# A change to a kernel

A Trainium2 kernel in Tile for eight cores. Each change is traced through the code before it is run; then its result is given, and at the end why.

## The inputs

From the reference program:

~~~python
D_MODEL = 1024
BATCH = 1
SEQ = 1024
DEPTH = 1
GRID_W = 64
CTX_LEN = 256
N_HEADS = 8
N_KV_HEADS = 2
HEAD_DIM = 128
Q_PER_KV = N_HEADS // N_KV_HEADS
ATTN_WIDTH = N_HEADS * HEAD_DIM
KV_WIDTH = N_KV_HEADS * HEAD_DIM
WINDOW = 128
BLOCK = 128
ROPE_THETA = 10000.0
D_RNN = D_MODEL
N_LRU_BLOCKS = 16
LRU_BLOCK = D_RNN // N_LRU_BLOCKS
LRU_C = 8.0
LRU_CONV_W = 4
LRU_CONV_LEFT = 2
N_DIRS = 2
D_FF = 3 * D_MODEL
FFN_CONV_W = 3
N_MOD = 6
EPS = 1e-6
NEG_INF = -1e30
IN_SPLITS = (D_RNN, D_RNN, ATTN_WIDTH, KV_WIDTH, KV_WIDTH, D_MODEL, D_MODEL)
D_IN = sum(IN_SPLITS)
kernel_name = 'hybrid_rglru_swa_convffn_prefix_dit'
_drawn_inputs = setup_float32
def setup_float32(seed: int = 0) -> dict:
    key = jax.random.key(0)
    ks = jax.random.split(key, 32)
    def nrm(k, shape, scale):
        return jax.random.normal(k, shape, jnp.float32) * scale
    u = jax.random.uniform(ks[14], (DEPTH, N_DIRS, D_RNN), jnp.float32, 0.9, 0.999)
    a0 = u ** (1.0 / LRU_C)
    return {
        'x': nrm(ks[0], (BATCH, SEQ, D_MODEL), 1.0),
        'c': nrm(ks[1], (BATCH, D_MODEL), 1.0),
        'ctx': nrm(ks[2], (BATCH, CTX_LEN, D_MODEL), 1.0),
        'c_ctx': nrm(ks[3], (D_MODEL,), 1.0),
        'w_mod': nrm(ks[4], (DEPTH, D_MODEL, N_MOD * D_MODEL), 0.5 * D_MODEL ** -0.5),
        'b_mod': nrm(ks[5], (DEPTH, N_MOD * D_MODEL), 0.02),
        'norm1_w': 1.0 + nrm(ks[6], (DEPTH, D_MODEL), 0.02),
        'w_in': nrm(ks[7], (DEPTH, D_MODEL, D_IN), D_MODEL ** -0.5),
        'lru_conv_w': nrm(ks[8], (DEPTH, LRU_CONV_W, D_RNN), LRU_CONV_W ** -0.5),
        'lru_conv_b': nrm(ks[9], (DEPTH, D_RNN), 0.02),
        'gate_a_w': nrm(ks[10], (DEPTH, N_DIRS, N_LRU_BLOCKS, LRU_BLOCK, LRU_BLOCK), LRU_BLOCK ** -0.5),
        'gate_a_b': nrm(ks[11], (DEPTH, N_DIRS, D_RNN), 0.02),
        'gate_x_w': nrm(ks[12], (DEPTH, N_DIRS, N_LRU_BLOCKS, LRU_BLOCK, LRU_BLOCK), LRU_BLOCK ** -0.5),
        'gate_x_b': nrm(ks[13], (DEPTH, N_DIRS, D_RNN), 0.02),
        'lru_lambda': jnp.log(a0) - jnp.log1p(-a0),
        'sink_logit': nrm(ks[15], (DEPTH, N_HEADS), 0.5),
        'w_o_rnn': nrm(ks[16], (DEPTH, D_RNN, D_MODEL), D_RNN ** -0.5),
        'w_o_attn': nrm(ks[17], (DEPTH, ATTN_WIDTH, D_MODEL), ATTN_WIDTH ** -0.5),
        'w_out': nrm(ks[18], (DEPTH, D_MODEL, D_MODEL), D_MODEL ** -0.5),
        'norm2_w': 1.0 + nrm(ks[19], (DEPTH, D_MODEL), 0.02),
        'w_up': nrm(ks[20], (DEPTH, D_MODEL, 2 * D_FF), D_MODEL ** -0.5),
        'ffn_conv_w': nrm(ks[21], (DEPTH, FFN_CONV_W, 2 * D_FF), FFN_CONV_W ** -0.5),
        'ffn_conv_b': nrm(ks[22], (DEPTH, 2 * D_FF), 0.02),
        'w_down': nrm(ks[23], (DEPTH, D_FF, D_MODEL), D_FF ** -0.5),
        'final_norm_w': 1.0 + nrm(ks[24], (D_MODEL,), 0.02),
    }
def setup_float32(seed=0):
    import zlib
    import numpy as np
    out = dict(_drawn_inputs(seed))
    spreads = {}
    factors = {'ctx': 2.918,
     'norm1_w': 6.571,
     'gate_a_b': 21.744,
     'gate_x_b': 8.0,
     'sink_logit': 8.0,
     'norm2_w': 8.0,
     'ffn_conv_b': 8.0,
     'final_norm_w': 8.028}
    for name, (base, spread) in spreads.items():
        noise = np.random.default_rng([zlib.crc32(name.encode()), seed]).standard_normal(out[name].shape)
        drawn = base * np.exp(spread * noise) if base else spread * noise
        out[name] = __import__('jax').numpy.asarray(drawn.astype(out[name].dtype))
    for name, factor in factors.items():
        out[name] = (out[name] * factor).astype(out[name].dtype)
    return out
def setup_inputs():
    return {k: jnp.asarray(v).astype(jnp.bfloat16) for k, v in setup_float32(0).items()}
~~~

## The kernel

This version passes the check below. Parts that the changes do not touch are left out, as marked.

~~~python
import numpy as np
import concourse.bass as bass
from concourse import mybir
from concourse.libnrt import PhysicalAddress, get_dma_mask_from_physical, logical_to_physical_core_id
BF = mybir.dt.bfloat16
F32 = mybir.dt.float32
OP = mybir.AluOpType
AF = mybir.ActivationFunctionType
AX = mybir.AxisListType
CORES = ("core_a", "core_b", "hbm")
GROUPS = [list(range(8))]
NEG = -1e30
EPS = 1e-6
def input_shard_spec():
    return {
        "x": (None, CORES, None),
        "ctx": (None, CORES, None),
        "c": (None, CORES),
        "c_ctx": (CORES,),
        "w_mod": (None, CORES, None),
        "lru_conv_w": (None, None, CORES),
        "lru_conv_b": (None, CORES),
# ... lines 23 to 29 left out
def _consts():
# ... lines 31 to 48 left out
    cs = np.zeros((2, 128, 64))
    for k, full in enumerate((cos, sin)):
        cs[k, 0:64, 0:16] = full[0:64, ::64]
        cs[k, 64:128] = full[64:128, 0:64]
    return np.concatenate([ident, perm, mprev, mnext, cs[0], cs[1], cos, sin], axis=1)
def _bc(ap, n):
    dims = [list(d) for d in ap.ap]
    return bass.AP(tensor=ap.tensor, offset=ap.offset, ap=[dims[0], [0, n]] + dims[1:])
def kernel(tc, ins, outs):
    nc = tc.nc
    from ml_dtypes import bfloat16
    cst_d = nc.inline_tensor(_consts().astype(bfloat16), name="cst")
    E = mybir.EngineType
    with (
        tc.sbuf_pool(name="base", bufs=1) as base,
        tc.psum_pool(name="ps", bufs=2) as ps,
        tc.manual_schedule(engines={E.PE, E.Activation, E.DVE, E.SP, E.Pool}),
    ):
        _body(tc, nc, ins, outs, cst_d, base, ps)
def _body(tc, nc, ins, outs, cst_d, base, ps):
    V, S, G, T = nc.vector, nc.scalar, nc.gpsimd, nc.tensor
    dma = nc.sync.dma_start
    sc_q = float(128 ** -0.5)
    SYNC = mybir.DependencyInfo(mybir.DependencyClass.Sync, mybir.DependencyReason.DATA)
    def after(d, inst):
        tc.add_manual_dep(d.ins, inst.ins.name, SYNC, reason="pace the load")
        return d
    def carve(ap):
        return ap.rearrange("p (a b) -> p a b", a=8)
    def mm(nm="mm"):
        return ps.tile([128, 512], F32, name=nm, tag="mm", bufs=4)
    def big(nm="S"):
        return ps.tile([128, 1024], F32, name=nm, tag="S", bufs=2)
    def send(cc, sem, d, s, **pat):
        inc = cc.remote_dma_broadcast_einops(d, s, remote_sem=cc.sems[sem], **pat)
        cc.wait_inc(cc.sems[sem], inc, acquire=[d])
    AG = dict(repeat="R p f -> S p R f")
    A2A = dict(rearrange="R p S f -> S p R f")
    cst = base.tile([128, 640], BF, name="cst_sb")
    rope = base.tile([128, 2, 1024], BF, name="rope")
# ... lines 89 to 91 left out
    csO = base.tile([128, 2, 128], BF, name="csO")
    hxT = base.tile([128, 8, 1280], BF, name="hxT")
    xg_ = base.tile([128, 10240], BF, name="xg", tag="xg")
    xg = xg_[:, 0:8192].rearrange("p (j r f) -> p j r f", j=4, r=8)
    xgc = xg_[:, 8192:10240].rearrange("p (r f) -> p r f", r=8)
    xo = base.tile([128, 1024], BF, name="xo")
    xoT = base.tile([128, 8, 128], BF, name="xoT")
    w5 = base.tile([128, 5, 8, 128], BF, name="w5", tag="w5")
    wkv = base.tile([128, 8, 512], BF, name="wkv")
    wor = base.tile([128, 8, 1024], BF, name="wor", tag="wor")
    woa = base.tile([128, 8, 1024], BF, name="woa", tag="woa")
    wup = base.tile([128, 8, 2, 384], BF, name="wup")
    wmod2 = base.tile([128, 4096], BF, name="wmod2")
    fnA = base.tile([128, 512], BF, name="fnA")
    prA = base.tile([128, 56], F32, name="prA")
    prB = base.tile([128, 11], F32, name="prB")
    prC = base.tile([128, 32], F32, name="prC")
    mod1 = base.tile([128, 16, 2], F32, name="mod1")
    mod2 = base.tile([128, 32], F32, name="mod2")
    s1 = base.tile([128, 8, 2], F32, name="s1")
    s2 = base.tile([128, 8], F32, name="s2")
    g1h = base.tile([128, 8], F32, name="g1h")
    onesb = base.tile([128, 128], BF, name="onesb")
    onec = base.tile([128, 1], F32, name="onec")
    epsc = base.tile([128, 1], F32, name="epsc")
    dum = base.tile([128, 1], F32, name="dum")
    sinkb = base.tile([128, 1], BF, name="sinkb")
    c1 = base.tile([128, 2], F32, name="c1")
    nc1 = base.tile([128, 2], F32, name="nc1")
    gb_h = base.tile([128, 4], F32, name="gb_h")
    cdiag = base.tile([128, 4, 128], BF, name="cdiag")
    gw = base.tile([128, 4, 128], BF, name="gw")
    sh2b = base.tile([128, 8], BF, name="sh2b")
    prowB = base.tile([11, 128], BF, name="prowB")
    prowC = base.tile([32, 128], BF, name="prowC")
    p2s = base.tile([128, 32], F32, name="p2s")
    p2g = base.tile([128, 8, 32], F32, name="p2g")
    sil = base.tile([128, 2], BF, name="sil")
    negB = base.tile([128, 6], F32, name="negB")
    bup = base.tile([128, 6], F32, name="bup")
    early_cm = tc.sbuf_pool(name="early", bufs=1)
    early = early_cm.__enter__()
    cc2 = early.tile([128, 2], BF, name="cc2")
    wmod1 = early.tile([128, 2048], BF, name="wmod1")
    cx = early.tile([32, 1024], BF, name="cx")
    prowA = early.tile([56, 128], BF, name="prowA")
    w_in = ins["w_in"]
    dma(out=xo[:], in_=ins["x"][0])
    S.dma_start(out=cc2[:, 0:1], in_=ins["c"][:, :].rearrange("a b -> b a"))
    S.dma_start(out=cc2[:, 1:2], in_=ins["c_ctx"][:].unsqueeze(1))
# ... lines 142 to 145 left out
    def load_w(slot, off):
        return dma(out=w5[:, slot], in_=w_in[0, :, bass.ds(off, 128)].rearrange("(k p) c -> p k c", p=128))
    load_w(0, pid * 128)
    dma(out=prowA[0:8, :], in_=ins["norm1_w"][0].rearrange("(k p) -> k p", p=128))
# ... lines 150 to 159 left out
    th = early.tile([128, 2], F32, name="th")
    junk = early.tile([128, 1024], BF, name="junk")
    junk2 = early.tile([32, 1024], BF, name="junk2")
    ssq = early.tile([128, 2], F32, name="ssq")
    rstd = early.tile([128, 2], F32, name="rstd")
    S.activation(dum[:], onec[:], AF.Exp)
    V.tensor_scalar(th[:], cc2[:], -80.0, None, OP.max)
    S.activation(th[:], th[:], AF.Exp, scale=-1.0)
    S.activation(dum[:], onec[:], AF.Sqrt)
    V.scalar_tensor_tensor(junk[:], xo[:], 1.0, xo[:], OP.mult, OP.mult, accum_out=ssq[:, 0:1])
    V.tensor_scalar(th[:], th[:], 1.0, None, OP.add)
    V.reciprocal(th[:], th[:])
    V.tensor_tensor(sil[:], th[:], cc2[:], OP.mult)
    S.activation(rstd[:, 0:1], ssq[:, 0:1], AF.Sqrt, scale=1.0 / 1024, bias=epsc[:])
    S.activation(junk2[:], cx[:], AF.Square, accum_out=ssq[0:32, 1:2])
    S.activation(rstd[0:32, 1:2], ssq[0:32, 1:2], AF.Sqrt, scale=1.0 / 1024, bias=epsc[0:32, :])
    pm1 = mm("pm1")
    for ct in range(16):
        T.matmul(pm1[:, 2 * ct:2 * ct + 2], wmod1[:, 128 * ct:128 * ct + 128], sil[:], start=True, stop=True)
    p1s = early.tile([128, 32], F32, name="p1s")
    p1g = early.tile([128, 8, 32], F32, name="p1g")
    dgx = early.tile([128, 128], BF, name="dgx")
    dgc = early.tile([32, 32], BF, name="dgc")
# ... lines 183 to 185 left out
    front = tc.collective(replica_groups=GROUPS, shared_outs=[p1g[:], xg_[:]], sems=6)
    cc = front.__enter__()
    send(cc, 0, p1g[:], p1s[:], **AG)
    xs = early.tile([128, 8, 128], BF, name="xs")
    xsc = early.tile([128, 8, 32], BF, name="xsc")
    for j in range(4):
# ... lines 192 to 198 left out
        else:
            S.copy(dst, p[:, 0:256])
    V.reciprocal(rstd[0:32, 1:2], rstd[0:32, 1:2])
    V.tensor_scalar(dgc[:], ident[0:32, 0:32], rstd[0:32, 1:2], None, OP.mult)
    pxc = big("pxc")
    for k in range(8):
        T.matmul(pxc[:, 32 * k:32 * k + 32], cx[:, 128 * k:128 * k + 128], dgc[:], start=True, stop=True)
    S.copy(xsc[:].rearrange("p k f -> p (k f)"), pxc[:, 0:256])
    def send_x(j):
        send(cc, 1 + j, xg[:, j], xs[:, 2 * j:2 * j + 2, :].rearrange("p k f -> p (k f)"), **AG)
    send_x(0)
    send_x(1)
    send(cc, 5, xgc, xsc[:].rearrange("p k f -> p (k f)"), **AG)
    send_x(2)
    send_x(3)
    front.__exit__(None, None, None)
    def spread_table(k):
        small = cst[:, 512 + 64 * k:576 + 64 * k]
        lo, hi = small[0:64, 0:16], small[64:128, :]
        G.tensor_copy(rope[0:64, k, :].rearrange("p (a b) -> p a b", a=16),
                      bass.AP(tensor=lo.tensor, offset=lo.offset, ap=[list(lo.ap[0]), [1, 16], [0, 64]]))
        G.tensor_copy(rope[64:128, k, :].rearrange("p (a b) -> p a b", a=16),
                      bass.AP(tensor=hi.tensor, offset=hi.offset, ap=[list(hi.ap[0]), [0, 16], [1, 64]]))
# ... lines 222 to 243 left out
    for h in range(2):
        dma(out=wup[:, :, h, :],
            in_=ins["w_up"][0, :, bass.ds(pid * 384 + 3072 * h, 384)].rearrange("(k p) c -> p k c", p=128))
    for h in range(2):
# ... lines 248 to 258 left out
    for k in range(8):
        T.transpose(pxb[:, 128 * k:128 * k + 128], xo[:, 128 * k:128 * k + 128], ident)
    S.copy(xoT[:].rearrange("p k q -> p (k q)"), pxb)
    ptB = mm("ptB")
    T.transpose(ptB[:].bitcast(BF)[:, 0:11], prowB[:, :], ident[0:11, 0:11])
# ... lines 264 to 267 left out
    def mod_x(k):
        j, kk = k // 2, k % 2
        V.tensor_scalar(hxT[:, k, 0:1024].rearrange("p (r t) -> p r t", r=8), xg[:, j, :, 128 * kk:128 * kk + 128],
                        s1[:, k, 0:1], mod1[:, k, 0:1], OP.mult, OP.add)
        for c_ in range(2):
            T.matmul(prx[:, 512 * c_:512 * c_ + 512], w5[:, 0, k, :], hxT[:, k, 512 * c_:512 * c_ + 512],
                     start=(k == 0), stop=(k == 7))
    def mod_c(k, on_act=False):
        dst, src = hxT[:, k, 1024:1280].rearrange("p (r t) -> p r t", r=8), xgc[:, :, 32 * k:32 * k + 32]
        if on_act:
            S.activation(dst, src, AF.Identity, scale=s1[:, k, 1:2], bias=mod1[:, k, 1:2])
        else:
            V.tensor_scalar(dst, src, s1[:, k, 1:2], mod1[:, k, 1:2], OP.mult, OP.add)
        T.matmul(prc[:, 0:256], w5[:, 0, k, :], hxT[:, k, 1024:1280], start=(k == 0), stop=(k == 7))
# ... lines 282 to 286 left out
    t_a = early.tile([128, 2], F32, name="t_a")
    t_b = early.tile([128, 2], F32, name="t_b")
    V.tensor_scalar(t_a[:], lam, -1.0, None, OP.mult)
    V.tensor_tensor(t_b[:], t_a[:], lam, OP.max)
    S.activation(t_b[:], t_b[:], AF.Exp, scale=-1.0)
    S.activation(t_b[:], t_b[:], AF.Ln, bias=onec[:])
    S.activation(dum[:], onec[:], AF.Gelu_apprx_tanh)
# ... lines 294 to 306 left out
    hso = base.tile([128, 8, 160], BF, name="hso")
    for k in range(8):
        G.tensor_scalar(hso[:, k, 0:128], xs[:, k, :], s1[:, k, 0:1], mod1[:, k, 0:1], OP.mult, OP.add)
        G.tensor_scalar(hso[:, k, 128:160], xsc[:, k, :], s1[:, k, 1:2], mod1[:, k, 1:2], OP.mult, OP.add)
    V.scalar_tensor_tensor(t_a[:], t_a[:], 0.0, t_b[:], OP.max, OP.add)
    V.tensor_scalar(c1[:], t_a[:], 4.0, None, OP.mult)
    V.tensor_scalar(nc1[:], t_a[:], -4.0, None, OP.mult)
    early_cm.__exit__(None, None, None)
    mid_cm = tc.sbuf_pool(name="mid", bufs=1, reuse_waits="tile")
    mid = mid_cm.__enter__()
    rxp = mid.tile([128, 1286], BF, name="rxp", tag="rxp")
    for lo, hi in ((0, 2), (258, 261), (1285, 1286)):
        V.memset(rxp[:, lo:hi], 0.0)
    V.tensor_copy(rxp[:, 2:258], prc[:, 0:256])
    V.tensor_copy(rxp[:, 261:773], prx[:, 0:512])
    S.copy(rxp[:, 773:1285], prx[:, 512:1024])
    CH = ((0, 512), (512, 512), (1024, 256))
    xc = mid.tile([128, 1536], BF, name="xc")
    qc = mid.tile([128, 1024], BF, name="qc")
    gl = mid.tile([128, 1024], BF, name="gl")
    qss = []
    def q_chunk(c_):
        if not qss:
            qss.append(mid.tile([128, 1286], BF, name="qs", tag="rxp"))
        qs = qss[0]
        sl = slice(512 * c_, 512 * c_ + 512)
        p = mm("pq")
        for k in range(8):
            T.matmul(p[:], w5[:, 1, k, :], hxT[:, k, sl], start=(k == 0), stop=(k == 7))
        V.tensor_tensor(qc[:, sl], p[:], cosT[:, sl], OP.mult)
        V.tensor_tensor(qs[:, sl], p[:], sinT[:, sl], OP.mult)
    def rg_chunk(c_):
        sl = slice(512 * c_, 512 * c_ + 512)
        p = mm("rg")
        for k in range(8):
            T.matmul(p[:], w5[:, 2, k, :], hxT[:, k, sl], start=(k == 0), stop=(k == 7))
        S.activation(gl[:, sl], p[:], AF.Gelu_apprx_tanh)
    def conv1d(lo, n):
        o = 0 if lo == 1024 else 259 + lo
        p = mm("cv")
        for k in range(4):
            T.matmul(p[:, 0:n], cdiag[:, k, :], rxp[:, o + k:o + k + n], start=(k == 0), stop=(k == 3))
        if lo == 1024:
            S.activation(xc[:, 0:256], p[:, 0:256], AF.Identity, bias=cvb)
            V.tensor_copy(xc[:, 1280:1536], xc[:, 0:256])
        else:
            V.tensor_scalar(xc[:, 256 + lo:256 + lo + n], p[:, 0:n], cvb, None, OP.add)
    rr = [None, None]
    ii = [None, None]
    aa = [None, None]
    tt = [None, None]
    ss = [None, None]
    def gate(d, g):
        xo_ = 256 * d
        if g == 0:
            rr[d] = dst = mid.tile([128, 1280], F32, name=f"r{d}", tag=f"r{d}")
        else:
            ii[d] = dst = mid.tile([128, 1280], BF, name=f"i{d}")
        pa, pb = big("gS"), mm("gm")
        for c_ in range(2):
            T.matmul(pa[:, 512 * c_:512 * c_ + 512], gw[:, 2 * d + g, :], xc[:, xo_ + 512 * c_:xo_ + 512 * c_ + 512],
                     start=True, stop=True)
        T.matmul(pb[:, 0:256], gw[:, 2 * d + g, :], xc[:, xo_ + 1024:xo_ + 1280], start=True, stop=True)
        bias = gb_h[:, 2 * d + g:2 * d + g + 1]
        S.activation(dst[:, 0:1024], pa[:], AF.Tanh, scale=0.5, bias=bias)
        S.activation(dst[:, 1024:1280], pb[:, 0:256], AF.Tanh, scale=0.5, bias=bias)
    def decay(d):
        aa[d] = mid.tile([128, 1280], F32, name=f"a{d}")
        tt[d] = mid.tile([128, 1280], BF, name=f"t{d}")
        S.activation(aa[d][:], rr[d][:], AF.Exp, scale=nc1[:, d:d + 1], bias=nc1[:, d:d + 1])
        S.activation(tt[d][:], rr[d][:], AF.Tanh, scale=c1[:, d:d + 1], bias=c1[:, d:d + 1])
    def inject_sq(d):
        ss[d] = mid.tile([128, 1280], BF, name=f"s{d}")
        V.tensor_tensor(ss[d][:], aa[d][:], aa[d][:], OP.mult)
    def inject(d):
        V.tensor_scalar(ss[d][:], ss[d][:], 1.0, None, OP.add)
        return V.tensor_tensor(ss[d][:], ss[d][:], tt[d][:], OP.mult)
    xis = [None, None]
    def gated_mult(d):
        xis[d] = mid.tile([128, 1280], BF, name=f"xi{d}", tag="xi")
        G.tensor_tensor(xis[d][:], ii[d][:], xc[:, 256 * d:256 * d + 1280], OP.mult)
    def gated_add(d):
        G.tensor_tensor(ii[d][:], xis[d][:], xc[:, 256 * d:256 * d + 1280], OP.add)
    def load_sq(w, nm, h):
        return dma(out=w[:, 4 * h:4 * h + 4, :],
                   in_=ins[nm][0, 512 * h:512 * h + 512, :].rearrange("(k p) c -> p k c", p=128))
    rg_chunk(0)
    conv1d(*CH[2])
    conv1d(*CH[0])
    conv1d(*CH[1])
    gate(0, 0)
    gate(0, 1)
    gated_mult(0)
    gated_add(0)
    rg_chunk(1)
    gate(1, 0)
    gate(1, 1)
    S.activation(dum[:], onec[:], AF.Exp)
    pkk, pvv = mm("pkk"), mm("pvv")
    for hd in range(2):
        for k in range(8):
# ... lines 408 to 415 left out
    kvt = mid.tile([128, 2, 320], BF, name="kvt")
    kc_ = mid.tile([128, 2, 2, 128], BF, name="kc_")
    V.tensor_copy(kvt[:, :, 0:160], pkk[:, 0:320].rearrange("p (h f) -> p h f", h=2))
    for hd in range(2):
        for a_ in range(2):
            V.tensor_tensor(kc_[:, a_, hd, :], kvt[:, hd, 0:128], csO[:, a_, :], OP.mult)
    pk = mm("pk")
    for hd in range(2):
        T.matmul(pk[:, 128 * hd:128 * hd + 128], ident, kc_[:, 0, hd, :], start=True, stop=False)
        T.matmul(pk[:, 128 * hd:128 * hd + 128], perm, kc_[:, 1, hd, :], start=False, stop=True)
    V.tensor_copy(kvt[:, :, 160:288], pvv[:, 0:256].rearrange("p (h f) -> p h f", h=2))
    V.tensor_copy(kvt[:, :, 288:320], pvv[:, 256:320].rearrange("p (h f) -> p h f", h=2))
    V.tensor_copy(kvt[:, :, 0:128], pk[:, 0:256].rearrange("p (a b) -> p a b", a=2))
    kvs = mid.tile([128, 8, 320], BF, name="kvs", tag="kvs")
    for hd in range(2):
        ekv = V.tensor_copy(kvs[:, 4 * hd:4 * hd + 4, :], _bc(kvt[:, hd, :], 4))
    kvr = mid.tile([128, 8, 320], BF, name="kvr")
    land = base.tile([128, 8, 512], BF, name="land", tag="wkv")
    land = land[:].rearrange("p a b -> p (a b)")
    gabT = land[:, 0:2048].rearrange("p (s g f) -> p s g f", s=8, g=2)
    yrT = carve(land[:, 2048:3072])
    yaT = carve(land[:, 3072:4096])
    middle = tc.collective(replica_groups=GROUPS, shared_outs=[kvr[:], p2g[:], land], sems=5)
    cc = middle.__enter__()
    send(cc, 0, kvr[:], kvs[:], **A2A)
    after(dma(out=wmod2[:], in_=ins["w_mod"][0, :, 2048:6144]), ekv)
    load_sq(wor, "w_o_rnn", 0)
    decay(0)
    gated_mult(1)
    gated_add(1)
    inject_sq(0)
    inject(0)
    decay(1)
    qT = mid.tile([128, 1024], BF, name="qT")
    vct = mid.tile([128, 8, 32], BF, name="vct")
    q_chunk(0)
    V.tensor_copy(vct[:], kvr[:, :, 288:320])
    inject_sq(1)
    q_chunk(1)
    inject(1)
    load_sq(wor, "w_o_rnn", 1)
    vv = mid.tile([128, 2, 128], BF, name="vv")
    def q_rope(c_):
        sl = slice(512 * c_, 512 * c_ + 512)
        p = mm("qr")
        T.matmul(p[:], ident, qc[:, sl], start=True, stop=False)
        T.matmul(p[:], perm, qss[0][:, sl], start=False, stop=True)
        S.activation(qT[:, sl], p[:], AF.Copy, scale=sc_q)
    def v_tokens():
        pv = mm("pv")
        pvb = pv[:].bitcast(BF)
        for t in range(2):
            T.transpose(pvb[:, 128 * t:128 * t + 128], vct[:, 4 * t:4 * t + 4, :].rearrange("p a b -> p (a b)"), ident)
        S.copy(vv[:].rearrange("p a b -> p (a b)"), pvb[:, 0:256])
    load_sq(woa, "w_o_attn", 0)
    wout_ = base.tile([128, 10240], BF, name="wout", tag="xg")
    wout = wout_[:, 0:8192].rearrange("p (k c) -> p k c", k=8)
    gg = [None, None]
    hs = []
    ww = []
    def weigh(d, eng):
        gg[d] = mid.tile([128, 1280], BF, name=f"g{d}", tag=f"s{d}")
        eng.tensor_tensor(gg[d][:], ii[d][:], ww[d][:], OP.mult)
    def scan(d, half):
        g_ = gg[d]
        if half == 0:
            hs.append(mid.tile([128, 1280], BF, name=f"h{d}", tag=f"i{d}"))
        h = hs[d]
        sl = slice(640 * half, 640 * half + 640) if d == 0 else slice(1279 - 640 * half, 639 if half == 0 else None, -1)
        init = 0.0 if half == 0 else (h[:, 639:640] if d == 0 else h[:, 640:641])
        V.tensor_tensor_scan(h[:, sl], aa[d][:, sl], g_[:, sl], init, OP.mult, OP.add)
    def rnn_out():
        yr = mid.tile([128, 1024], BF, name="yr")
        G.tensor_tensor(yr[:], hs[0][:, 256:1280], hs[1][:, 0:1024], OP.add)
        ey_ = G.tensor_tensor(yr[:], yr[:], gl[:], OP.mult)
        send(cc, 2, yrT, yr[:].rearrange("p (s f) -> p s f", s=8), **A2A)
        return ey_
    ya = mid.tile([128, 1280], BF, name="ya", tag="s0")
    gab = mid.tile([128, 1280], F32, name="gab", tag="r0")[:].bitcast(BF)[:, 0:2048].rearrange("p (s g f) -> p s g f", s=8, g=2)
    st_ = {}
    def blocks(b):
        return [x for x in (b - 1, b, b + 1) if 0 <= x < 8]
    def scores(b):
        blks = blocks(b)
        nl = 128 * len(blks)
        lo = 512 - nl
        sp = big("sp")
        q = qT[:, 128 * b:128 * b + 128]
        masks = ([(lo, mprev)] if b > 0 else []) + ([(384, mnext)] if b < 7 else [])
        T.matmul(sp[:, lo:512], q, kvr[:, blks[0]:blks[-1] + 1, 0:128], start=True, stop=False)
        for mi, (mo, mk) in enumerate(masks):
            T.matmul(sp[:, mo:mo + 128], ident, mk, start=False, stop=(mi == len(masks) - 1))
        T.matmul(sp[:, 512:768], q, kvr[:, :, 128:160], start=True, stop=True)
        T.matmul(sp[:, 768:769], onesb[0:1, :], sinkb[0:1, :], start=True, stop=True)
        nm = mid.tile([128, 1], F32, name="nm", bufs=3)
        den = mid.tile([128, 1], F32, name="den", bufs=3)
        P = mid.tile([128, 642], BF, name="P", bufs=3)
        n = 769 - lo
        V.tensor_reduce(nm[:], sp[:, lo:769], AX.X, OP.max, negate=True)
        S.activation(P[:, 0:n], sp[:, lo:769], AF.Exp, bias=nm[:], accum_out=den[:])
        st_[b] = [P, den, n - 1, None]
    def normalise(b):
        P, den, n, _ = st_[b]
        V.reciprocal(den[:], den[:])
        V.tensor_scalar(P[:, 0:n], P[:, 0:n], den[:], None, OP.mult)
    def transposes(b):
        P, den, n, _ = st_[b]
        pt_ = mm("pT")
        pt = pt_[:].bitcast(BF)
        for x in range(n // 128):
            T.transpose(pt[:, 128 * x:128 * x + 128], P[:, 128 * x:128 * x + 128], ident)
        PT = mid.tile([128, 640], BF, name="PT", bufs=2)
        if b in (3, 5, 7):
            V.tensor_copy(PT[:, 0:n], pt[:, 0:n])
        else:
            S.copy(PT[:, 0:n], pt[:, 0:n])
        st_[b][3] = PT
    def output(b, col=None):
        P, den, n, PT = st_.pop(b)
        po = mm("po")
        tiles = blocks(b) + [8, 9]
        for x, tl in enumerate(tiles):
            T.matmul(po[:, 0:128], kvr[:, tl, 160:288] if tl < 8 else vv[:, tl - 8, :], PT[:, 128 * x:128 * x + 128], start=(x == 0), stop=(x == len(tiles) - 1))
        if col is not None:
            h, c_ = col // 3, col % 3
            for k in range(8):
                T.matmul(po[:, 128:129], wup[:, k, h, 128 * c_:128 * c_ + 128], sh2b[:, k:k + 1], start=(k == 0), stop=(k == 7))
        e = S.copy(ya[:, 128 * b:128 * b + 128], po[:, 0:128])
        if col is not None:
            S.activation(negB[:, col:col + 1], po[:, 128:129], AF.Copy, scale=-1.0)
        return e
    gps = {}
    def gate_mm(i, ks=range(8)):
        gi, c_ = i // 2, i % 2
        if 0 in ks:
            gps[i] = mm("ga")
        p = gps[i]
        for k in ks:
            T.matmul(p[:], w5[:, 3 + gi, k, :], hxT[:, k, 512 * c_:512 * c_ + 512], start=(k == 0), stop=(k == 7))
    def gate_act(i):
        gi, c_ = i // 2, i % 2
        S.activation(gab[:, 4 * c_:4 * c_ + 4, gi, :], gps[i][:].rearrange("p (s f) -> p s f", s=4), AF.Tanh, scale=0.5)
    def merge_part(p, w, src, gq, c_, o=None):
        ct = 4 * gq + c_
        o = 128 * c_ if o is None else o
        for k in range(8):
            T.matmul(p[:, o:o + 128], w[:, k, 128 * ct:128 * ct + 128], src[:, k, :], start=(k == 0), stop=(k == 7))
    sh2, g2 = mod2[:, 8:16], mod2[:, 24:32]
    def conv_params():
        pc = mm("pc")
        pcb = pc[:].bitcast(BF)
        T.transpose(pcb[:, 0:32], prowC[:, :], ident[0:32, 0:32])
        V.tensor_copy(prC[:], pcb[:, 0:32])
    def up_shift():
        taps = prC[:, 0:18].rearrange("p (h w c) -> p h w c", h=2, w=3)
        bq = bup[:].rearrange("p (h c) -> p h c", h=2)
        G.tensor_tensor(bq, taps[:, :, 0, :], taps[:, :, 1, :], OP.add)
        G.tensor_tensor(bq, bq, taps[:, :, 2, :], OP.add)
        G.tensor_tensor(bup[:], bup[:], negB[:], OP.mult)
        G.tensor_tensor(bup[:], prC[:, 18:24], bup[:], OP.subtract)
    def root(d):
        w_ = mid.tile([128, 1280], BF, name=f"w{d}", tag=f"t{d}")
        S.activation(w_[:], ss[d][:], AF.Sqrt, scale=0.25)
        ww.append(w_)
    def mod_partial():
        pm2 = mm("pm2")
        for ct in range(32):
            T.matmul(pm2[:, ct:ct + 1], wmod2[:, 128 * ct:128 * ct + 128], sil[:, 0:1], start=True, stop=True)
        ep = V.tensor_copy(p2s[:], pm2[:, 0:32])
        send(cc, 1, p2g[:], p2s[:], **AG)
        after(load_sq(woa, "w_o_attn", 1), ep)
        for h in range(2):
            load_sq(wout, "w_out", h)
    def mod_total():
        G.tensor_tensor(p2g[:, 0:4, :], p2g[:, 0:4, :], p2g[:, 4:8, :], OP.add)
        G.tensor_tensor(p2g[:, 0:2, :], p2g[:, 0:2, :], p2g[:, 2:4, :], OP.add)
        G.tensor_tensor(mod2[:], p2g[:, 0, :], p2g[:, 1, :], OP.add)
        G.tensor_tensor(mod2[:], mod2[:], bmod[:, 16:48], OP.add)
        G.tensor_copy(sh2b[:], sh2)
        G.tensor_scalar(g1h[:], mod2[:, 0:8], 0.5, None, OP.mult)
        G.tensor_scalar(s2[:], mod2[:, 16:24], 1.0, None, OP.add)
        G.tensor_tensor(s2[:], s2[:], n2w, OP.mult)
    gate_mm(0)
    gate_act(0)
    S.activation(dum[:], onec[:], AF.Sqrt)
    root(0)
    q_rope(0)
    gate_mm(1)
    root(1)
    S.activation(dum[:], onec[:], AF.Exp)
    scores(0)
    scores(1)
    q_rope(1)
    gate_act(1)
    weigh(0, V)
    weigh(1, G)
    scan(0, 0)
    normalise(0)
    scores(2)
    gate_mm(2)
    v_tokens()
    conv_params()
    transposes(0)
    gate_act(2)
    mod_partial()
    scan(0, 1)
    normalise(1)
    scores(3)
    transposes(1)
    gate_mm(3, range(3))
    output(0)
    scan(1, 0)
    normalise(2)
    scores(4)
    gate_mm(3, range(3, 6))
    transposes(2)
    output(1)
    scan(1, 1)
    mod_total()
    ey = rnn_out()
    normalise(3)
    gate_mm(3, range(6, 8))
    scores(5)
    gate_act(3)
    transposes(3)
    output(2, 0)
    normalise(4)
    scores(6)
    transposes(4)
    output(3, 1)
    normalise(5)
    scores(7)
    transposes(5)
    output(4, 2)
    send(cc, 3, gabT.rearrange("p s g f -> p s (g f)"), gab.rearrange("p s g f -> p s (g f)"), **A2A)
    normalise(6)
    transposes(6)
    output(5, 3)
    normalise(7)
    transposes(7)
    output(6, 4)
    ey = output(7, 5)
    pRs = [mm("mg"), mm("mg")]
    for gq in range(2):
        for c_ in range(4):
            merge_part(pRs[gq], wor, yrT, gq, c_)
    send(cc, 4, yaT, carve(ya[:, 0:1024]), **A2A)
    up_shift()
    middle.__exit__(None, None, None)
    w_down = ins["w_down"][0].rearrange("(r c p) d -> c p r d", r=8, c=3)
    wd = [base.tile([128, 8, 1024], BF, name="wd0", tag="wor")]
    def load_wd(c, h):
        return dma(out=wd[c][:, 4 * h:4 * h + 4, :], in_=w_down[c][:, 4 * h:4 * h + 4, :])
    after(load_wd(0, 0), ey)
    m12 = mid.tile([128, 8, 320], BF, name="m12", tag="kvs")
    m12 = m12[:].rearrange("p a b -> p (a b)")
    m1 = m12[:, 0:1024].rearrange("p (a b) -> p a b", a=8)
    m2 = m12[:, 1024:2048].rearrange("p (a b) -> p a b", a=8)
    def merge_gate(dst, gi, p, o, c0, n):
        sl = slice(c0, c0 + n)
        return V.scalar_tensor_tensor(dst[:, sl, :], gabT[:, sl, gi, :], 1.0,
                                      p[:, o:o + 128 * n].rearrange("p (s f) -> p s f", s=n), OP.add, OP.mult)
    for gq in range(2):
        merge_gate(m1, 0, pRs[gq], 0, 4 * gq, 4)
    for c0, n in ((0, 4), (4, 2), (6, 2)):
        p = mm("mg")
        for c_ in range(n):
            merge_part(p, woa, yaT, 0, c0 + c_, o=128 * c_)
        em = merge_gate(m2, 1, p, 0, c0, n)
        V.tensor_tensor(m1[:, c0:c0 + n, :], m1[:, c0:c0 + n, :], m2[:, c0:c0 + n, :], OP.add)
    fn_src = bass.AP(tensor=ins["final_norm_w"], offset=0, ap=[[512, 2], [0, 64], [1, 512]])
    after(dma(out=fnA[:], in_=fn_src), em)
    x2T = base.tile([128, 8, 128], F32, name="x2T")
    x2q = carve(mid.tile([128, 1280], BF, name="x2q", tag="t1")[:, 0:1024])
    S.activation(dum[:], onec[:], AF.Sqrt)
    psq = big("psq")
    h2 = carve(mid.tile([128, 1280], BF, name="h2", tag="t0")[:, 0:1024])
    h2g_ = base.tile([128, 8, 1280], BF, name="h2g", tag="hxT")
    h2g = h2g_[:].rearrange("p k t -> p (k t)")[:, 0:8192].rearrange("p (k t) -> p k t", k=8)
    rs2 = mid.tile([128, 128], F32, name="rs2")
    rsg = base.tile([128, 4096], BF, name="rsg", tag="wmod2")[:, 0:2048].bitcast(F32)
    def square_sum(ct):
        T.matmul(psq[:, 0:128], onesb[:], x2q[:, ct, :], start=(ct == 0), stop=(ct == 7))
    with tc.collective(replica_groups=GROUPS, shared_outs=[h2g, rsg], sems=5) as cc:
        pws = [mm("wo") for _ in range(2)]
        def wo_mm(ct, ks):
            for k in ks:
                T.matmul(pws[ct][:, 0:128], wout[:, k, 128 * ct:128 * ct + 128], m1[:, k, :], start=(k == 0), stop=(k == 7))
        wo_mm(0, range(6))
        wo_mm(1, range(6))
        for ct in range(8):
# ... lines 707 to 712 left out
            V.scalar_tensor_tensor(x2T[:, ct, :], p[:, 0:128], g1h[:, ct:ct + 1], xoT[:, ct, :], OP.mult, OP.add)
            S.activation(h2[:, ct, :], x2T[:, ct, :], AF.Copy, scale=s2[:, ct:ct + 1])
            V.tensor_tensor(x2q[:, ct, :], x2T[:, ct, :], x2T[:, ct, :], OP.mult)
            if ct > 1:
                square_sum(ct - 2)
            if ct % 2 == 1:
                j = ct // 2
                send(cc, j, h2g[:, 2 * j:2 * j + 2, :].rearrange("p k (r t) -> p k r t", r=8), h2[:, 2 * j:2 * j + 2, :],
                     repeat="R p k t -> S p k R t")
        square_sum(6)
        square_sum(7)
        S.activation(rs2[:], psq[:, 0:128], AF.Sqrt, scale=1.0 / 1024, bias=epsc[:])
        erec = V.reciprocal(rs2[:], rs2[:])
        send(cc, 4, carve(rsg), rs2[:], **AG)
    S.activation(dum[:], onec[:], AF.Gelu_apprx_tanh)
    mid_cm.__exit__(None, None, None)
    late_cm = tc.sbuf_pool(name="late", bufs=1, reuse_waits="tile")
    late = late_cm.__enter__()
    hh = late.tile([128, 3, 1024], BF, name="hh")
    wd.append(base.tile([128, 8, 1024], BF, name="wd1", tag="woa"))
    wd.append(base.tile([128, 10240], BF, name="wd2", tag="xg")[:, 0:8192].rearrange("p (k c) -> p k c", k=8))
    hhT = base.tile([128, 5, 8, 128], BF, name="hhT", tag="w5")
    og_t = late.tile([128, 8192], BF, name="og")
    og = og_t[:]
    tail = tc.collective(replica_groups=GROUPS, shared_outs=[hhT[:], og_t[:]], sems=5)
    cc = tail.__enter__()
    def exchange(c):
        send(cc, c, hhT[:, c], hh[:, c, :].rearrange("p (s t) -> p s t", s=8), **A2A)
    def up(unit, chunks, ks):
        c_, h = unit
        for k in ks:
            for tk in range(2):
                T.matmul(chunks[tk], wup[:, k, h, 128 * c_:128 * c_ + 128], h2g[:, k, 512 * tk:512 * tk + 512],
                         start=(k == 0), stop=(k == 7))
    def taps_of(unit):
        c_, h = unit
        w = [prC[:, 9 * h + 3 * i + c_:9 * h + 3 * i + c_ + 1] for i in range(3)]
        return w, bup[:, 3 * h + c_:3 * h + c_ + 1], negB[:, 3 * h + c_:3 * h + c_ + 1]
    def scaled(unit):
        t_ = late.tile([128, 1026], F32, name="t_", bufs=3)
        nb_ = taps_of(unit)[2]
        V.tensor_copy(t_[:, 0:1026:1025], bass.AP(tensor=nb_.tensor, offset=nb_.offset, ap=[list(nb_.ap[0]), [0, 2]]))
        return t_
    tts = {}
    def rescale(n_, part_):
        if n_ not in tts:
            tts[n_] = scaled(seq[n_])
            us[n_] = late.tile([128, 1024], F32, name="u", bufs=4)
        t_, u = tts[n_], us[n_]
        w, bc, _ = taps_of(seq[n_])
        lo, n, p = part_
        e = V.tensor_tensor(t_[:, lo + 1:lo + n + 1], p, rsg[:, lo:lo + n], OP.mult)
        S.activation(u[:, lo:lo + n], t_[:, lo + 1:lo + n + 1], AF.Identity, scale=w[1], bias=bc)
        return e
    us = {}
    def tap(n_, i, lo, hi):
        t_, u = tts[n_], us[n_]
        w = taps_of(seq[n_])[0]
        V.scalar_tensor_tensor(u[:, lo:hi], t_[:, lo + i:hi + i], w[i], u[:, lo:hi], OP.mult, OP.add)
    def side_tap(n_):
        t_, u = tts[n_], us[n_]
        w = taps_of(seq[n_])[0]
        u2 = late.tile([128, 1024], F32, name="u2", bufs=2)
        S.activation(u2[:], t_[:, 2:1026], AF.Copy, scale=w[2])
        G.tensor_tensor(u[:], u[:], u2[:], OP.add)
    gas = {}
    def gelu(n_, lo=0, hi=1024):
        if lo == 0:
            gas[n_] = late.tile([128, 1024], BF, name="ga", bufs=2)
        S.activation(gas[n_][:, lo:hi], us[n_][:, lo:hi], AF.Gelu_apprx_tanh)
    def wide_unit():
        p = big("pu")
        return [p[:, 0:512], p[:, 512:1024]], [(0, 1024, p[:])]
    def split_unit():
        pa, pb = mm("pua"), mm("pub")
        return [pa[:], pb[:]], [(0, 512, pa[:]), (512, 512, pb[:])]
    def up_half(n_, tk):
        c_, h = seq[n_]
        for k in range(8):
            T.matmul(units[n_][0][tk], wup[:, k, h, 128 * c_:128 * c_ + 128], h2g[:, k, 512 * tk:512 * tk + 512],
                     start=(k == 0), stop=(k == 7))
    seq = [(0, 0), (0, 1), (1, 0), (1, 1), (2, 0), (2, 1)]
# ... lines 795 to 826 left out
    MID = 511
# ... lines 828 to 848 left out
    PIECES = ((0, 64), (64, 64))
# ... lines 850 to 852 left out
    def piece(t, off, n):
        return t[:, 64 * off:64 * (off + n)].rearrange("p (s f) -> p s f", s=8)
    def down(c, pi, dts=range(8)):
        off, n = PIECES[pi]
        for d0, nd, a_ in acc[pi]:
            for dt in range(d0, d0 + nd):
                if dt not in dts:
                    continue
                o = n * (dt - d0)
                for r in range(8):
                    T.matmul(a_[:, o:o + n], wd[c][:, r, 128 * dt:128 * dt + 128], hhT[:, c, r, off:off + n],
                             start=(c == 0 and r == 0 and dt == d0), stop=(c == 2 and r == 7 and dt == d0 + nd - 1))
    x3s, sqs, pms, fss, ots = {}, {}, {}, {}, {}
    def residual(pi, grp):
        off, n = PIECES[pi]
        if grp == 0:
            x3s[pi] = late.tile([128, 8, n], BF, name=f"x3_{off}")
            sqs[pi] = late.tile([128, 8, 128 // n, n], BF, name=f"sq_{off}")
        x3, sq = x3s[pi], sqs[pi]
        d0, nd, a_ = acc[pi][grp]
        ds_ = slice(d0, d0 + nd)
        y3_ = late.tile([128, 4, n], F32, name="y3", bufs=2)
        y3 = y3_[:, 0:nd]
# ... lines 876 to 882 left out
    def stats(pi):
# ... lines 884 to 892 left out
        pms[pi] = pm = late.tile([128, 8 * n], F32, name="pm")
# ... lines 894 to 897 left out
        fss[pi] = fs = late.tile([128, 1], F32, name=f"fs_{off}")
        S.activation(fs[:], pf[:, 0:1], AF.Sqrt, scale=1.0 / 1024, bias=epsc[:])
    def deliver(cc, pi):
        off, n = PIECES[pi]
        w = 8 * n
        fs = fss[pi]
        ots[pi] = ot = late.tile([128, w], BF, name=f"ot_{off}")
# ... lines 905 to 907 left out
        for arm in tc.SwitchCoreId([mybir.EngineType.Pool]):
# ... lines 909 to 912 left out
            if me != 0:
                cc.remote_dma(og_[:, me, :], ot[:], remote_sem=cc.sems[3 + pi], pid=dst.pnc, routing_id=dst.rid,
                              dma_engine_mask=mask)
            if me == 0:
                count = 0
                for r in range(1, 8):
                    src = PhysicalAddress.from_phys(logical_to_physical_core_id(root + r, arm.node_id_4),
                                                    node_id=arm.node_id_4)
                    count += bin(get_dma_mask_from_physical(src.phys, dst.phys)).count("1")
                cc.wait_inc(cc.sems[3 + pi], count, acquire=[og_])
    down(0, 0)
    down(0, 1)
# ... lines 925 to 929 left out
    stats(0)
    deliver(cc, 0)
    for grp, (d0, nd, _) in enumerate(acc[1]):
        down(2, 1, range(d0, d0 + nd))
        residual(1, grp)
    stats(1)
    deliver(cc, 1)
    tail.__exit__(None, None, None)
    with tc.If(pid == 0):
        o4 = outs[0][0].rearrange("(r q) d -> q r d", q=128)
        def store(pi, own):
            off, n = PIECES[pi]
            w = 8 * n
            for g in range(128 // n):
                dst = o4[off:off + n, :, w * g:w * g + w]
                if own:
                    dma(out=dst[:, 0, :], in_=ots[pi][n * g:n * g + n, :])
                else:
                    dma(out=dst[:, 1:8, :], in_=piece(og, off, n)[n * g:n * g + n, 1:8, :])
# ... lines 949 to 954 left out
~~~

## The check

Each version is built for the chip and then run in the instruction-level simulator with its race detector on. The run must end, and the outputs must be finite and agree with the reference within bounds. A version can fail by a data race, a semaphore race, a deadlock, NaN or inf, wrong values, a read of memory that it has not written, or a refusal by the build. The simulator fills memory that was never written with NaN and refuses most reads of bytes that still belong to an earlier tile. Tile gives a tile its slot at its first write; tiles of one tag take their slots in the order in which the code first writes them, while other ready work may be reordered; a deadlock over slots is found when the kernel is built.

## Change 1, to the kernel above

~~~diff
--- before.py
+++ after.py
@@ -333,6 +333,10 @@
         p = mm("pq")
         for k in range(8):
             T.matmul(p[:], w5[:, 1, k, :], hxT[:, k, sl], start=(k == 0), stop=(k == 7))
+        return p
+    def q_trig(c_, p):
+        qs = qss[0]
+        sl = slice(512 * c_, 512 * c_ + 512)
         V.tensor_tensor(qc[:, sl], p[:], cosT[:, sl], OP.mult)
         V.tensor_tensor(qs[:, sl], p[:], sinT[:, sl], OP.mult)
     def rg_chunk(c_):
@@ -377,7 +381,7 @@
         S.activation(tt[d][:], rr[d][:], AF.Tanh, scale=c1[:, d:d + 1], bias=c1[:, d:d + 1])
     def inject_sq(d):
         ss[d] = mid.tile([128, 1280], BF, name=f"s{d}")
-        V.tensor_tensor(ss[d][:], aa[d][:], aa[d][:], OP.mult)
+        (V, G)[d].tensor_tensor(ss[d][:], aa[d][:], aa[d][:], OP.mult)
     def inject(d):
         V.tensor_scalar(ss[d][:], ss[d][:], 1.0, None, OP.add)
         return V.tensor_tensor(ss[d][:], ss[d][:], tt[d][:], OP.mult)
@@ -440,19 +444,18 @@
     send(cc, 0, kvr[:], kvs[:], **A2A)
     after(dma(out=wmod2[:], in_=ins["w_mod"][0, :, 2048:6144]), ekv)
     load_sq(wor, "w_o_rnn", 0)
+    qT = mid.tile([128, 1024], BF, name="qT")
+    vct = mid.tile([128, 8, 32], BF, name="vct")
     decay(0)
     gated_mult(1)
-    gated_add(1)
     inject_sq(0)
+    q_trig(0, q_chunk(0))
     inject(0)
     decay(1)
-    qT = mid.tile([128, 1024], BF, name="qT")
-    vct = mid.tile([128, 8, 32], BF, name="vct")
-    q_chunk(0)
+    pq1 = q_chunk(1)
+    inject_sq(1)
+    gated_add(1)
     V.tensor_copy(vct[:], kvr[:, :, 288:320])
-    inject_sq(1)
-    q_chunk(1)
-    inject(1)
     load_sq(wor, "w_o_rnn", 1)
     vv = mid.tile([128, 2, 128], BF, name="vv")
     def q_rope(c_):
@@ -525,25 +528,23 @@
         for x in range(n // 128):
             T.transpose(pt[:, 128 * x:128 * x + 128], P[:, 128 * x:128 * x + 128], ident)
         PT = mid.tile([128, 640], BF, name="PT", bufs=2)
-        if b in (3, 5, 7):
+        if b in (0, 1, 3, 5, 7):
             V.tensor_copy(PT[:, 0:n], pt[:, 0:n])
         else:
             S.copy(PT[:, 0:n], pt[:, 0:n])
         st_[b][3] = PT
-    def output(b, col=None):
+    def output(b, cols=()):
         P, den, n, PT = st_.pop(b)
         po = mm("po")
         tiles = blocks(b) + [8, 9]
         for x, tl in enumerate(tiles):
             T.matmul(po[:, 0:128], kvr[:, tl, 160:288] if tl < 8 else vv[:, tl - 8, :], PT[:, 128 * x:128 * x + 128], start=(x == 0), stop=(x == len(tiles) - 1))
-        if col is not None:
+        for j, col in enumerate(cols):
             h, c_ = col // 3, col % 3
             for k in range(8):
-                T.matmul(po[:, 128:129], wup[:, k, h, 128 * c_:128 * c_ + 128], sh2b[:, k:k + 1], start=(k == 0), stop=(k == 7))
-        e = S.copy(ya[:, 128 * b:128 * b + 128], po[:, 0:128])
-        if col is not None:
-            S.activation(negB[:, col:col + 1], po[:, 128:129], AF.Copy, scale=-1.0)
-        return e
+                T.matmul(po[:, 128 + j:129 + j], wup[:, k, h, 128 * c_:128 * c_ + 128], sh2b[:, k:k + 1], start=(k == 0), stop=(k == 7))
+            S.activation(negB[:, col:col + 1], po[:, 128 + j:129 + j], AF.Copy, scale=-1.0)
+        return S.copy(ya[:, 128 * b:128 * b + 128], po[:, 0:128])
     gps = {}
     def gate_mm(i, ks=range(8)):
         gi, c_ = i // 2, i % 2
@@ -596,71 +597,72 @@
         G.tensor_scalar(s2[:], mod2[:, 16:24], 1.0, None, OP.add)
         G.tensor_tensor(s2[:], s2[:], n2w, OP.mult)
     gate_mm(0)
+    q_rope(0)
+    scores(0)
+    scores(1)
+    q_trig(1, pq1)
+    v_tokens()
+    gate_mm(1)
+    conv_params()
     gate_act(0)
     S.activation(dum[:], onec[:], AF.Sqrt)
+    normalise(0)
+    normalise(1)
+    transposes(0)
+    inject(1)
+    output(0)
     root(0)
-    q_rope(0)
-    gate_mm(1)
+    transposes(1)
     root(1)
     S.activation(dum[:], onec[:], AF.Exp)
-    scores(0)
-    scores(1)
+    output(1)
+    scores(2)
+    weigh(0, V)
+    mod_partial()
+    scores(3)
+    gate_act(1)
+    scan(0, 0)
     q_rope(1)
-    gate_act(1)
-    weigh(0, V)
-    weigh(1, G)
-    scan(0, 0)
-    normalise(0)
-    scores(2)
+    normalise(2)
+    transposes(2)
     gate_mm(2)
-    v_tokens()
-    conv_params()
-    transposes(0)
+    mod_total()
+    scan(0, 1)
+    scores(4)
+    output(2, (0,))
+    normalise(3)
+    weigh(1, V)
+    transposes(3)
     gate_act(2)
-    mod_partial()
-    scan(0, 1)
-    normalise(1)
-    scores(3)
-    transposes(1)
-    gate_mm(3, range(3))
-    output(0)
+    scores(5)
+    gate_mm(3, range(4))
     scan(1, 0)
-    normalise(2)
-    scores(4)
-    gate_mm(3, range(3, 6))
-    transposes(2)
-    output(1)
+    output(3, (1,))
+    normalise(4)
+    transposes(4)
+    scores(6)
+    gate_mm(3, range(4, 8))
     scan(1, 1)
-    mod_total()
     ey = rnn_out()
-    normalise(3)
-    gate_mm(3, range(6, 8))
-    scores(5)
-    gate_act(3)
-    transposes(3)
-    output(2, 0)
-    normalise(4)
-    scores(6)
-    transposes(4)
-    output(3, 1)
+    output(4, (2,))
     normalise(5)
     scores(7)
     transposes(5)
-    output(4, 2)
+    gate_act(3)
     send(cc, 3, gabT.rearrange("p s g f -> p s (g f)"), gab.rearrange("p s g f -> p s (g f)"), **A2A)
+    output(5, (3,))
     normalise(6)
     transposes(6)
-    output(5, 3)
+    output(6, (4, 5))
     normalise(7)
     transposes(7)
-    output(6, 4)
-    ey = output(7, 5)
+    ey = output(7)
+    send(cc, 4, yaT, carve(ya[:, 0:1024]), **A2A)
+    up_shift()
     pRs = [mm("mg"), mm("mg")]
     for gq in range(2):
         for c_ in range(4):
             merge_part(pRs[gq], wor, yrT, gq, c_)
-    send(cc, 4, yaT, carve(ya[:, 0:1024]), **A2A)
-    up_shift()
     middle.__exit__(None, None, None)
     w_down = ins["w_down"][0].rearrange("(r c p) d -> c p r d", r=8, c=3)
     wd = [base.tile([128, 8, 1024], BF, name="wd0", tag="wor")]
~~~

### Trace

1. The diff, in order.
- `q_chunk` is split. It now returns the `mm` tile `p`; `q_trig(c_, p)` writes `qc` and `qs` (tag `rxp`).
- `inject_sq(1)` moves from Vector to GpSimd and writes `ss[1]` (tag `s1`).
- After the first `send`, the order of the `decay`, `inject` and `q_` calls changes. `gated_add(1)` moves later, and `inject(1)` leaves this block.
- `transposes` copies `PT` on Vector for b = 0 and 1 also.
- `output` takes a tuple `cols` and writes `po` columns 128+j and `negB`; the `ya` copy becomes the last instruction.
- The attention schedule is rewritten: `output`, `root`, `weigh`, `scan`, `gate_mm`, `gate_act`, `mod_partial` and `mod_total` all move. `weigh(1)` moves to Vector. `send(cc, 4, ...)` and `up_shift()` now precede the `merge_part` calls. Tags involved include `mm`, `S`, `P`, `PT`, `s0`, `s1`, `t0`, `t1`, `i0`, `i1`.

2. Is `qs` a valid name in `q_trig`? `q_chunk` still runs `qss.append(...)` on its first call, and `q_trig(0, q_chunk(0))` evaluates `q_chunk(0)` first. The tile's first write is `V.tensor_tensor(qs[:, sl], ...)`. The earlier tile of tag `rxp` was last read by the `conv1d` matmuls, which precede it. `q_rope(0)` reads `qc[:, 0:512]` and `qs[:, 0:512]` after `q_trig(0)`, and `q_rope(1)` comes after `q_trig(1, pq1)`. Names and contents are in order.

3. Is `inject_sq(1)` legal on GpSimd? Both inputs are `aa[1]`, F32 in SBUF, and the output is BF in SBUF; no PSUM is touched. GpSimd's order is `gated_mult(1)`, `inject_sq(1)`, `gated_add(1)`. `aa[1]` is written by `decay(1)` on Scalar before it, and that does not wait on `gated_add(1)`. `inject(1)` on Vector reads `ss[1]` through a tracked dependency. Legal and ordered.

4. Can the `mm` slots (4) run out? First writes in order: pq0, pq1, ga0, qr0, pv, ga1, pc, pT0, po0, pT1, po1, pm2, qr1, pT2, ga2, ... After `scores(1)`, pq1 is freed by `q_trig(1, pq1)`, qr0 by the scaled copy into `qT`, and pv by its `S.copy`. So ga0, ga1 and pc can be live together with one more tile. ga0 is freed by `gate_act(0)`, which stands ahead of `output(0)` on Scalar. ga1 stays live until `gate_act(1)`, past po1 and pm2, leaving three slots to turn over. Slots come from a free pool, so a long-held tile costs one slot and does not block the others. No exhaustion shows here.

5. `P`, `nm`, `den` (3 slots) and `PT` (2 slots). `scores(3)` needs the first `P` released; its last reader is `transposes(0)`, which is earlier. `scores(4)` follows `transposes(1)`, and `scores(7)` follows `transposes(4)`. `transposes(2)` follows `output(0)`, and `transposes(5)` follows `output(3)`. All release in time.

6. `output` with `cols`. The last use, `output(6, (4, 5))`, writes columns 128 and 129. `start=True` clears written bits over the bank but not the data, as the Trainium skill's PSUM page states, and columns 0:128 have already finished accumulating. `sh2b` is written by `mod_total()`, which precedes `output(2, (0,))`. Values 0 to 5 each appear once, so `negB` is filled before `up_shift()`.

7. Tags `t0`, `t1`. `root(0)` first writes `w0` (tag `t0`) after `inject(0)` has read `tt[0]`. `root(1)` follows `inject(1)` likewise. These rotate correctly.

8. Tag `s0` in the one-buffer `mid` pool. Three tiles use it:
- `ss[d] = mid.tile([128, 1280], BF, name=f"s{d}")`, which for d = 0 carries the name `s0` as its tag;
- `gg[d] = mid.tile(..., name=f"g{d}", tag=f"s{d}")`;
- `ya = mid.tile([128, 1280], BF, name="ya", tag="s0")`, which the diff leaves alone.

There is one slot, and each tile takes it at its first write. Does the new order of first writes keep s0, g0, ya?

Before the change the writes were `inject_sq(0)`, then `root(0)` reading `ss[0]`, then `weigh(0, V)` writing `g0`, both halves of `scan(0, ...)` reading it but the first `output(0)` after `scan(0, 1)`. The order was s0, g0, ya, with every release ahead of the next claim.

After the change the relevant calls read: `inject(1)`, `output(0)`, `root(0)`, `transposes(1)`, `root(1)`, Exp, `output(1)`, `scores(2)`, `weigh(0, V)`. The first write of `ya` is `S.copy(ya[:, 128 * b:128 * b + 128], po[:, 0:128])` with b = 0, and it now precedes both `root(0)` and `weigh(0, V)`.

9. Following the claim. `ya` needs the `s0` slot, held by `ss[0]`. `ss[0]` is released only after its last reader, `S.activation(w_[:], ss[d][:], AF.Sqrt, scale=0.25)` in `root(0)`. That instruction is on Scalar behind the `ya` copy of `output(0)`. Scalar is among the `manual_schedule` engines, so its order is that of the code, and the Trainium skill's PSUM page describes that queue as strict FIFO. The copy waits for `root(0)`'s read, and `root(0)` waits behind the copy. This is a cycle on one engine.

10. Could moving `root(0)` ahead of the copy dissolve it? Then `ya` would take the slot second, and `g0` would wait for `ya`'s release. `ya` is last read by `send(cc, 4, yaT, ...)`, placed after `rnn_out()` and its `send(cc, 2, ...)`. `rnn_out` needs `hs[0]`, hence `scan(0, ...)`, hence `g0`. Vector would also stall at `weigh(0, V)`, with `normalise(2)` behind it, so `output(2)` could never add its part of `ya`. The cycle closes a second way. Giving `g0` the slot before `ya` would contradict the rule that tiles of one tag are first written in code order.

11. Remaining places, briefly. `gab` (tag `r0`) is first written in `gate_act(0)`, after `decay(0)` read `rr[0]`. `h0` and `h1` (tags `i0`, `i1`) are first written in `scan` after `weigh` read `ii`. `weigh(1, V)` writes `g1` (tag `s1`) after `root(1)` read `ss[1]`. None of these adds a cycle. Sends 0, 1, 2, 3 and 4 use separate semaphores of the five.

12. Weighing. The only fault found is the early first write of `ya`, and it does not depend on timing: one slot, an occupant whose last reader sits behind the claimant on the same queue. A slot cycle is met while the kernel is built, before any race or value could be seen. The forecast is a deadlock over tag `s0`, reported at build.

Verdict before the run: it deadlocks (chance of passing: 3 in 100).

### Result

The version deadlocked.

~~~text
concourse.bass_interp.DeadlockException: Deadlock detected!
Tile ya_584 (needed by I-658, InstTensorCopy from kernel.py::547) is waiting for a slot of tag 's0' of pool 'mid' (bufs=1); all of that tag's slots are held by s0_547.
Tile qr_745 (needed by I-746, InstMatmult from kernel.py::464) is waiting for a slot of tag 'mm' of pool 'ps' (bufs=4); all of that tag's slots are held by ga_626, pm2_692, po_653, po_672.
If the tiles on a line above must be live at the same time, raise bufs= for their tag or give some of them another tag.
Core 0, ins I-660, InstActivation from kernel.py::579 deadlocked waiting for instruction I-658, InstTensorCopy from kernel.py::547 to start in instruction I-660
Core 0, ins I-670, InstActivation from kernel.py::579 deadlocked waiting for instruction I-660, InstActivation from kernel.py::579 to start in instruction I-670
Core 0, ins I-671, InstActivation from kernel.py::617 deadlocked waiting for instruction I-670, InstActivation from kernel.py::579 to start in instruction I-671
Core 0, ins I-678, InstTensorCopy from kernel.py::547 deadlocked waiting for instruction I-671, InstActivation from kernel.py::617 to start in instruction I-678
Core 0, ins I-689, InstActivation from kernel.py::518 deadlocked waiting for instruction I-678, InstTensorCopy from kernel.py::547 to start in instruction I-689
Core 0, ins I-691, InstTensorTensor from kernel.py::481 deadlocked waiting for instruction I-660, InstActivation from kernel.py::579 to complete in instruction I-691
Core 0, ins I-691, InstTensorTensor from kernel.py::481 deadlocked waiting for instruction I-658, InstTensorCopy from kernel.py::547 to start in instruction I-691
Core 0, ins I-725, InstTensorCopy from kernel.py::585 deadlocked waiting for instruction I-691, InstTensorTensor from kernel.py::481 to start in instruction I-725
[cut]
~~~

## Trying a fix

Steps 8 and 9 found it: I-658 is the `ya` copy of `output(0)`, I-660 is `root(0)`, the last reader of s0_547. The full `mm` tag follows from it. `ya` needs a slot free by then: `xi`, of equal size, last read in `gated_add(1)`.

~~~diff
--- before.py
+++ after.py
@@ -494,5 +494,5 @@
         send(cc, 2, yrT, yr[:].rearrange("p (s f) -> p s f", s=8), **A2A)
         return ey_
-    ya = mid.tile([128, 1280], BF, name="ya", tag="s0")
+    ya = mid.tile([128, 1280], BF, name="ya", tag="xi")
     gab = mid.tile([128, 1280], F32, name="gab", tag="r0")[:].bitcast(BF)[:, 0:2048].rearrange("p (s g f) -> p s g f", s=8, g=2)
     st_ = {}
~~~

Tag `xi` becomes xi0, xi1, ya, each 1280 BF elements, so the pool does not grow. `gated_add(1)` on GpSimd needs nothing from `output(0)` or later. Tag `s0` keeps only s0, g0. The four `mm` slots recount cleanly: ga1 is held long, while pm2, po0 and po1 now drain. The remaining risk is a value or race fault that the deadlock hid, or a left-out use of `xi`. Chance of passing: 87 in 100.

The patched version passed the check.

The run confirms that moving `ya` off tag `s0` cures the fault; the patched version was not run on a chip. Every call of the change keeps its place. The patch puts one new wait in place of the old one: the first `ya` copy now has to follow the read of the second `xi` tile by `gated_add(1)` on GpSimd. The printed code shows no other tag with this slip. The pass also shows that the hidden fault named as a risk did not appear in the check.

## Why change 1 failed

The rule that decides the case is the check's: a tile takes its slot at its first write, and the tiles of a tag do so in code order. With one slot, every reader of the earlier tile must be able to finish before the next tile's first write. That Scalar keeps the written order comes from `manual_schedule`; the cycle itself comes from the code and the message.

In the kernel before the change, `root(0)`, `weigh(0, V)` and both `scan(0, ...)` halves preceded `output(0)`.

On a chip. The build stops while the instructions are being ordered, so no program exists and nothing reaches a chip.

The trace in hindsight. Steps 8 and 9 decided it: the order of first writes in `s0`, then the Scalar cycle.

Step 4 did not foresee the message's second line, in which all four `mm` slots are held, but that follows from the `s0` cycle. Its conclusion, that the `mm` slots do not run out by themselves, stands: the patched version leaves the `mm` tiles and their order as they were, and passes.

Step 10's second cycle was not run. The failing run leaves races and values of the new schedule open; the patched version passed the check on both.

To carry over. When a change reorders calls in a manually ordered kernel, list for every tag the first write of each tile and the last use of the tile whose slot it takes. Check that no such use has to wait for the new tile's first write, whether it stands behind it on the same engine or depends on it through other engines, as in step 10. With one slot, the tile before is always the one that must be released.
